# Overlapping one decode sequence's softmax tail with the next sequence's cache pages: a 25-slot page ring, early page loads and finer waits on the shared score bank

A Trainium2 kernel in raw Bass, reviewed for correctness before it was run.

## The reference

~~~python
import jax, jax.numpy as jnp
from jax import lax
import numpy as np
D_MODEL = 1024
BATCH = 1
SEQ = 512
DEPTH = 2
DEC_BATCH = 8
DEC_SEQ = 1
PAST_LEN = 2048
PAGE_SIZE = 128
N_MIXERS = 2
N_MLA_LAYERS = (DEPTH + 1) // 2
N_POOL_LAYERS = DEPTH // 2
EPS = 1e-6
N_HEADS = 8
QK_NOPE_DIM = 128
QK_ROPE_DIM = 64
V_HEAD_DIM = 128
Q_LORA_RANK = 384
KV_LORA_RANK = 256
CACHE_ROW = KV_LORA_RANK + QK_ROPE_DIM
ROPE_THETA = 10000.0
ATTN_SCALE = (QK_NOPE_DIM + QK_ROPE_DIM) ** -0.5
Q_BLOCK = 128
POOL_WINDOWS = (2, 4, 8, 16)
POOL_GROUPS = len(POOL_WINDOWS)
POOL_GROUP_DIM = D_MODEL // POOL_GROUPS
POOL_STATE_LEN = max(POOL_WINDOWS) - 1
PEER_HEADS = 8
PEER_N_KEYS = 128
PEER_N_EXPERTS = PEER_N_KEYS * PEER_N_KEYS
PEER_TOPK = 16
PEER_QUERY_DIM = 256
PEER_HALF = PEER_QUERY_DIM // 2
PEER_BLOCK = 128
PAGE_POOL_NUM = 5
PAGE_POOL_DEN = 4
kernel_name = 'hybrid_mla_pool_peer_adaln_step'
def rmsnorm(x, g):
    xf = x.astype(jnp.float32)
    y = xf * lax.rsqrt(jnp.mean(xf * xf, axis=-1, keepdims=True) + EPS)
    return (y * g.astype(jnp.float32)).astype(x.dtype)
def modulate(h, shift, scale):
    return h * (1 + scale[:, None, :]) + shift[:, None, :]
def adaln(c, w, b):
    return jnp.split(jax.nn.silu(c) @ w + b, 6, axis=-1)
def rope_tables(pos):
    inv = ROPE_THETA ** (-jnp.arange(0, QK_ROPE_DIM, 2, dtype=jnp.float32) / QK_ROPE_DIM)
    ang = pos.astype(jnp.float32)[:, None] * inv[None, :]
    return jnp.cos(ang), jnp.sin(ang)
def apply_rope(x, cos, sin):
    xf = x.astype(jnp.float32)
    x1, x2 = xf[..., :QK_ROPE_DIM // 2], xf[..., QK_ROPE_DIM // 2:]
    return jnp.concatenate([x1 * cos - x2 * sin, x1 * sin + x2 * cos], -1).astype(x.dtype)
def mla_project(h, pos, w_in, g_q_lat, g_kv_lat, w_uq, g_qn_nope, g_qn_rope, g_kn_rope):
    b, t, _ = h.shape
    z = h @ w_in
    cq = rmsnorm(z[..., :Q_LORA_RANK], g_q_lat)
    lat = rmsnorm(z[..., Q_LORA_RANK:Q_LORA_RANK + KV_LORA_RANK], g_kv_lat)
    cos, sin = rope_tables(pos)
    kr = apply_rope(rmsnorm(z[..., Q_LORA_RANK + KV_LORA_RANK:], g_kn_rope), cos, sin)
    q = (cq @ w_uq).reshape(b, t, N_HEADS, QK_NOPE_DIM + QK_ROPE_DIM)
    qn = rmsnorm(q[..., :QK_NOPE_DIM], g_qn_nope)
    qr = apply_rope(rmsnorm(q[..., QK_NOPE_DIM:], g_qn_rope), cos[:, None], sin[:, None])
    return qn, qr, lat, kr
def key_nope(lat, w_uk, g_kn_nope):
    return rmsnorm(jnp.einsum('...c,chd->...hd', lat, w_uk), g_kn_nope)
def mla_attend(qn, qr, kn, kr, lat, q_pos, k_pos, w_uv):
    s = (jnp.einsum('bqhd,bkhd->bhqk', qn, kn, preferred_element_type=jnp.float32)
         + jnp.einsum('bqhr,bkr->bhqk', qr, kr, preferred_element_type=jnp.float32)) * ATTN_SCALE
    s = jnp.where(k_pos[None, None, None, :] <= q_pos[None, None, :, None], s, -jnp.inf)
    p = jax.nn.softmax(s, axis=-1).astype(lat.dtype)
    ctx = jnp.einsum('bhqk,bkc->bqhc', p, lat)
    return jnp.einsum('bqhc,chv->bqhv', ctx, w_uv)
def mla_prompt(h, pos, w_in, g_q_lat, g_kv_lat, w_uq, w_uk, w_uv,
               g_qn_nope, g_qn_rope, g_kn_nope, g_kn_rope, w_out):
    b, s, _ = h.shape
    qn, qr, lat, kr = mla_project(h, pos, w_in, g_q_lat, g_kv_lat, w_uq, g_qn_nope, g_qn_rope, g_kn_rope)
    kn = key_nope(lat, w_uk, g_kn_nope)
    nqb = s // Q_BLOCK
    qn_b = qn.reshape(b, nqb, Q_BLOCK, N_HEADS, QK_NOPE_DIM).transpose(1, 0, 2, 3, 4)
    qr_b = qr.reshape(b, nqb, Q_BLOCK, N_HEADS, QK_ROPE_DIM).transpose(1, 0, 2, 3, 4)
    qp_b = pos.reshape(nqb, Q_BLOCK)
    def block(args):
        qn_i, qr_i, qp_i = args
        return mla_attend(qn_i, qr_i, kn, kr, lat, qp_i, pos, w_uv)
    o = lax.map(block, (qn_b, qr_b, qp_b))
    o = o.transpose(1, 0, 2, 3, 4).reshape(b, s, N_HEADS * V_HEAD_DIM)
    return o @ w_out, jnp.concatenate([lat, kr], -1)
def mla_sample(h, pos, cache, page_table, w_in, g_q_lat, g_kv_lat, w_uq, w_uk, w_uv,
               g_qn_nope, g_qn_rope, g_kn_nope, g_kn_rope, w_out):
    b, t, _ = h.shape
    qn, qr, lat, kr = mla_project(h, pos, w_in, g_q_lat, g_kv_lat, w_uq, g_qn_nope, g_qn_rope, g_kn_rope)
    new_rows = jnp.concatenate([lat, kr], -1)
    def one_seq(args):
        qn_i, qr_i, pages, rows_i = args
        past = cache[pages].reshape(-1, CACHE_ROW)
        rows = jnp.concatenate([past, rows_i.astype(past.dtype)], 0)
        lat_i, kr_i = rows[:, :KV_LORA_RANK], rows[:, KV_LORA_RANK:]
        kn_i = key_nope(lat_i, w_uk, g_kn_nope)
        k_pos = jnp.arange(rows.shape[0])
        return mla_attend(qn_i[None], qr_i[None], kn_i[None], kr_i[None], lat_i[None],
                          pos, k_pos, w_uv)[0]
    o = lax.map(one_seq, (qn, qr, page_table, new_rows))
    return o.reshape(b, t, N_HEADS * V_HEAD_DIM) @ w_out, new_rows
def pool_mixer(h, prefix, pos, w_pool, scale):
    b, t, _ = h.shape
    p = prefix.shape[1]
    ext = jnp.concatenate([prefix.astype(h.dtype), h], 1)
    extf = ext.astype(jnp.float32)
    cs = jnp.concatenate([jnp.zeros((b, 1, D_MODEL), jnp.float32), jnp.cumsum(extf, axis=1)], 1)
    end = cs[:, p + 1:p + 1 + t]
    parts = []
    for gi, w in enumerate(POOL_WINDOWS):
        ch = slice(gi * POOL_GROUP_DIM, (gi + 1) * POOL_GROUP_DIM)
        start = cs[:, p + 1 - w:p + 1 - w + t, ch]
        cnt = jnp.minimum(pos + 1, w).astype(jnp.float32)[None, :, None]
        parts.append((end[..., ch] - start) / cnt)
    d = (jnp.concatenate(parts, -1) - extf[:, p:]).astype(h.dtype)
    d = d.reshape(b, t, POOL_GROUPS, POOL_GROUP_DIM)
    y = jnp.einsum('btgc,gce->btge', d, w_pool).reshape(b, t, D_MODEL) * scale
    return y, ext[:, -POOL_STATE_LEN:]
def peer(h, w_q, subkeys, u, v):
    shp = h.shape
    flat = h.reshape(-1, D_MODEL)
    n = flat.shape[0]
    pad = (-n) % PEER_BLOCK
    blocks = jnp.pad(flat, ((0, pad), (0, 0))).reshape(-1, PEER_BLOCK, D_MODEL)
    def block(xb):
        q = (xb @ w_q).reshape(PEER_BLOCK, PEER_HEADS, 2, PEER_HALF)
        s = jnp.einsum('thpc,hpnc->thpn', q, subkeys).astype(jnp.float32)
        vals, idx = lax.top_k(s, PEER_TOPK)
        cand = (vals[:, :, 0, :, None] + vals[:, :, 1, None, :]).reshape(
            PEER_BLOCK, PEER_HEADS, PEER_TOPK * PEER_TOPK)
        best, ci = lax.top_k(cand, PEER_TOPK)
        i1 = jnp.take_along_axis(idx[:, :, 0], ci // PEER_TOPK, axis=-1)
        i2 = jnp.take_along_axis(idx[:, :, 1], ci % PEER_TOPK, axis=-1)
        e = (i1 * PEER_N_KEYS + i2).reshape(PEER_BLOCK, PEER_HEADS * PEER_TOPK)
        g = jax.nn.softmax(best, axis=-1).reshape(PEER_BLOCK, PEER_HEADS * PEER_TOPK)
        a = jax.nn.gelu(jnp.einsum('td,tkd->tk', xb, u[e]), approximate=False)
        return jnp.einsum('tk,tkd->td', (g * a).astype(xb.dtype), v[e])
    y = lax.map(block, blocks).reshape(-1, D_MODEL)[:n]
    return y.reshape(shp)
def setup_inputs(seed: int = 0) -> dict:
    key = jax.random.key(seed)
    ks = jax.random.split(key, 28)
    f32 = jnp.float32
    def nrm(k, shape, s):
        return jax.random.normal(k, shape, f32) * s
    def gain(k, shape):
        return 1.0 + 0.05 * jax.random.normal(k, shape, f32)
    n_pages = PAST_LEN // PAGE_SIZE
    n_used = DEC_BATCH * n_pages
    n_phys = (n_used * PAGE_POOL_NUM + PAGE_POOL_DEN - 1) // PAGE_POOL_DEN
    page_table = jax.random.permutation(ks[6], n_phys)[:n_used].reshape(DEC_BATCH, n_pages).astype(jnp.int32)
    L, A, P = DEPTH, N_MLA_LAYERS, N_POOL_LAYERS
    qk = QK_NOPE_DIM + QK_ROPE_DIM
    return {
        'x_prompt': nrm(ks[0], (BATCH, SEQ, D_MODEL), 1.0),
        'x_sample': nrm(ks[1], (DEC_BATCH, DEC_SEQ, D_MODEL), 1.0),
        'c_prompt': nrm(ks[2], (BATCH, D_MODEL), 1.0),
        'c_sample': nrm(ks[3], (DEC_BATCH, D_MODEL), 1.0),
        'cache_mla': nrm(ks[4], (A, n_phys, PAGE_SIZE, CACHE_ROW), 1.0),
        'state_pool': nrm(ks[5], (P, DEC_BATCH, POOL_STATE_LEN, D_MODEL), 1.0),
        'page_table': page_table,
        'norm_mix': gain(ks[7], (L, D_MODEL)),
        'norm_ffn': gain(ks[8], (L, D_MODEL)),
        'w_ada': nrm(ks[9], (L, D_MODEL, 6 * D_MODEL), 0.5 * D_MODEL ** -0.5),
        'b_ada': nrm(ks[10], (L, 6 * D_MODEL), 0.02),
        'w_mla_in': nrm(ks[11], (A, D_MODEL, Q_LORA_RANK + KV_LORA_RANK + QK_ROPE_DIM), D_MODEL ** -0.5),
        'g_q_lat': gain(ks[12], (A, Q_LORA_RANK)),
        'g_kv_lat': gain(ks[13], (A, KV_LORA_RANK)),
        'w_uq': nrm(ks[14], (A, Q_LORA_RANK, N_HEADS * qk), Q_LORA_RANK ** -0.5),
        'w_uk': nrm(ks[15], (A, KV_LORA_RANK, N_HEADS, QK_NOPE_DIM), KV_LORA_RANK ** -0.5),
        'w_uv': nrm(ks[16], (A, KV_LORA_RANK, N_HEADS, V_HEAD_DIM), KV_LORA_RANK ** -0.5),
        'g_qn_nope': gain(ks[17], (A, QK_NOPE_DIM)),
        'g_qn_rope': gain(ks[18], (A, QK_ROPE_DIM)),
        'g_kn_nope': gain(ks[19], (A, QK_NOPE_DIM)),
        'g_kn_rope': gain(ks[20], (A, QK_ROPE_DIM)),
        'w_mla_out': nrm(ks[21], (A, N_HEADS * V_HEAD_DIM, D_MODEL), (N_HEADS * V_HEAD_DIM) ** -0.5),
        'w_pool': nrm(ks[22], (P, POOL_GROUPS, POOL_GROUP_DIM, POOL_GROUP_DIM), POOL_GROUP_DIM ** -0.5),
        'pool_scale': gain(ks[23], (P, D_MODEL)),
        'w_peer_q': nrm(ks[24], (L, D_MODEL, PEER_HEADS * PEER_QUERY_DIM), D_MODEL ** -0.5),
        'peer_subkeys': nrm(ks[25], (L, PEER_HEADS, 2, PEER_N_KEYS, PEER_HALF), PEER_HALF ** -0.5),
        'peer_u': nrm(ks[26], (L, PEER_N_EXPERTS, D_MODEL), D_MODEL ** -0.5),
        'peer_v': nrm(ks[27], (L, PEER_N_EXPERTS, D_MODEL), PEER_HEADS ** -0.5),
    }
def reference(x_prompt, x_sample, c_prompt, c_sample, cache_mla, state_pool, page_table,
              norm_mix, norm_ffn, w_ada, b_ada, w_mla_in, g_q_lat, g_kv_lat, w_uq, w_uk, w_uv,
              g_qn_nope, g_qn_rope, g_kn_nope, g_kn_rope, w_mla_out, w_pool, pool_scale,
              w_peer_q, peer_subkeys, peer_u, peer_v):
    pos_p = jnp.arange(x_prompt.shape[1])
    pos_s = PAST_LEN + jnp.arange(x_sample.shape[1])
    xp, xs = x_prompt, x_sample
    rows_p, rows_s, pst_p, pst_s = [], [], [], []
    for l in range(DEPTH):
        sp = adaln(c_prompt, w_ada[l], b_ada[l])
        ss = adaln(c_sample, w_ada[l], b_ada[l])
        hp = modulate(rmsnorm(xp, norm_mix[l]), sp[0], sp[1])
        hs = modulate(rmsnorm(xs, norm_mix[l]), ss[0], ss[1])
        i = l // N_MIXERS
        if l % N_MIXERS == 0:
            mw = (w_mla_in[i], g_q_lat[i], g_kv_lat[i], w_uq[i], w_uk[i], w_uv[i],
                  g_qn_nope[i], g_qn_rope[i], g_kn_nope[i], g_kn_rope[i], w_mla_out[i])
            mp, r_p = mla_prompt(hp, pos_p, *mw)
            ms, r_s = mla_sample(hs, pos_s, cache_mla[i], page_table, *mw)
            rows_p.append(r_p)
            rows_s.append(r_s)
        else:
            zero_prefix = jnp.zeros((hp.shape[0], POOL_STATE_LEN, D_MODEL), hp.dtype)
            mp, st_p = pool_mixer(hp, zero_prefix, pos_p, w_pool[i], pool_scale[i])
            ms, st_s = pool_mixer(hs, state_pool[i], pos_s, w_pool[i], pool_scale[i])
            pst_p.append(st_p)
            pst_s.append(st_s)
        xp = xp + sp[2][:, None, :] * mp
        xs = xs + ss[2][:, None, :] * ms
        hp = modulate(rmsnorm(xp, norm_ffn[l]), sp[3], sp[4])
        hs = modulate(rmsnorm(xs, norm_ffn[l]), ss[3], ss[4])
        xp = xp + sp[5][:, None, :] * peer(hp, w_peer_q[l], peer_subkeys[l], peer_u[l], peer_v[l])
        xs = xs + ss[5][:, None, :] * peer(hs, w_peer_q[l], peer_subkeys[l], peer_u[l], peer_v[l])
    return (xp, xs, jnp.stack(rows_p), jnp.stack(rows_s), jnp.stack(pst_p), jnp.stack(pst_s))
_drawn_inputs = setup_inputs
def setup_inputs(seed=0):
    import zlib
    import numpy as np
    out = dict(_drawn_inputs(seed))
    spreads = {}
    factors = {'cache_mla': 4.049,
     'norm_ffn': 2.857,
     'g_q_lat': 8.0,
     'g_qn_nope': 8.0,
     'g_qn_rope': 8.0,
     'g_kn_nope': 8.0,
     'pool_scale': 3.859}
    for name, (base, spread) in spreads.items():
        noise = np.random.default_rng([zlib.crc32(name.encode()), seed]).standard_normal(out[name].shape)
        drawn = base * np.exp(spread * noise) if base else spread * noise
        out[name] = __import__('jax').numpy.asarray(drawn.astype(out[name].dtype))
    for name, factor in factors.items():
        out[name] = (out[name] * factor).astype(out[name].dtype)
    return out
~~~

## The kernel before

This version passed the check below.

Parts that the change does not touch are left out, as marked.

~~~python
from contextlib import ExitStack
import numpy as np
import concourse.bass as bass
from concourse import mybir
F32 = mybir.dt.float32
U32 = mybir.dt.uint32
I32 = mybir.dt.int32
ALU = mybir.AluOpType
ACT = mybir.ActivationFunctionType
AX_X = mybir.AxisListType.X
P = 128
D = 1024
DC = D // P
SEQ = 512
NT = SEQ // P
NS = 8
NC = NS + 1
PAST = 2048
PAGE = 128
NPG = PAST // PAGE
DEPTH = 2
EPS = 1e-6
NH = 8
NOPE, ROPE, VD = 128, 64, 128
QH = NOPE + ROPE
QL, KL = 384, 256
QLC, KLC = QL // P, KL // P
ROW = KL + ROPE
ZW = QL + KL + ROPE
SCALE = float(QH) ** -0.5
WINDOWS = (2, 4, 8, 16)
GD = D // 4
STATE = 15
PH = 8
NK = 128
TOPK = 16
PEER_HALF = 128
NQ = PH * 2
KK = PH * TOPK
NEG = -1.0e30
LOWEST = -3.0e38
GRP = 2
SLOTS = 8
HALF = P // 2
SROWS = PH * NS
WK = DC * 2 * NK + 2 * NK
ADA = 6 * D
UNIT = ADA // 4
UGRP = UNIT // 4
UROWS = 32
NSLICE = DC + 1
UNITS = DEPTH * 4
ADA_SLOTS = 4
def shape_constants():
# ... lines 55 to 59 left out
    for t in range(NT + 1):
        n = P if t < NT else NS
        rot[:n, t, 0] = np.tile(cos[t * P:t * P + n], 2)
        rot[:n, t, 1] = np.tile(sin[t * P:t * P + n], 2)
    i = np.arange(P)
    small = np.concatenate([
        np.eye(P), np.where(i[None, :] <= i[:, None], 0.0, NEG),
        (i[None, :SROWS] % NS == i[:, None]), (i[:, None] % NS == np.arange(NS)[None, :]),
        np.tile(np.arange(TOPK), (P, 1)), (i[:, None] % HALF == np.arange(HALF)[None, :]),
# ... lines 69 to 79 left out
def decoder_step(nc, T, O):
    ctx = ExitStack()
    with ctx:
        def sb(name, shape, dt=F32):
            return ctx.enter_context(nc.sbuf_tensor(name, shape, dt))
        sems = {}
        def sem(name):
            if name not in sems:
                sems[name] = ctx.enter_context(nc.semaphore(name))
            return sems[name]
        ada_rows = nc.dram_tensor("ada_rows", (DEPTH, NC, ADA), F32, kind="Internal").ap()
        W = 12240
# ... lines 92 to 120 left out
        w_ukT_at = pos[0]
        w_ukT = region(big, NH * KL, 16384).rearrange("p (h n) -> p h n", h=NH)
        w_out = ring[:, :, :]
        pos[0] = 0
        knT = region(work, NH * SEQ, W).rearrange("p (h n) -> p h n", h=NH)
        krT = region(work, SEQ, W)
        rows = region(work, (NT + 1) * ROW, W).rearrange("p (t n) -> p t n", t=NT + 1)
        latT = region(work, KLC * P, W).rearrange("p (c n) -> p c n", c=KLC)
        cqT = region(work, QLC * P, W).rearrange("p (c n) -> p c n", c=QLC)
# ... lines 130 to 134 left out
        ctxT = [region(work, KLC * P, W), cqT[:, 0:KLC, :].rearrange("p c n -> p (c n)")]
        rot = sb("rot", [P, 2, ROPE])
        spare = mod_smp[:, :, :].rearrange("p m n -> p (m n)")
        gain_all = spare[:, 0:ZW + QH + NOPE]
        sq = spare[:, ZW + QH + NOPE:ZW + QH + NOPE + NH * QH]
# ... lines 140 to 146 left out
        ada_stage = [pT[0][:, 0:UGRP], ring_all[:, ADA_SLOTS * UNIT + NH * QH:ADA_SLOTS * UNIT + NH * QH + UGRP]]
        ada_bank = lambda u: pb[u if u < 2 else 7]
        spread_groups = [(u, g) for u in range(2) for g in range(4)]
        SMP_GROUPS = 6
        def mod_pieces(u, g):
            at, end, out = u * UNIT + g * UGRP, u * UNIT + (g + 1) * UGRP, []
            while at < end:
                k_ = at // D
                stop = min(end, (k_ + 1) * D)
                out.append(((1, 0, 2)[k_], at - k_ * D, at - u * UNIT - g * UGRP, stop - at))
                at = stop
            return out
        rot_at = ZW + QH + NOPE + NH * QH
        rots = spare[:, rot_at:rot_at + NT * 2 * ROPE].rearrange("p (t a b) -> p t a b", t=NT, a=2)
        rot_of = lambda t: rots[:, t] if t < NT else rot[:, :, :]
        z_of = lambda t: z if t < NT else z_s
        h_of = lambda t: hbuf[:, 0, :] if t < NT else hbuf[:, 2, :]
        qs_of = lambda t: qs if t < NT else qs_s
        ks_of = lambda t: ks if t < NT else ks_s
        oT = hbuf[:, 2, :]
        latT_at = NH * SEQ + SEQ + (NT + 1) * ROW
        probs = [hT[:, 0:SEQ], hT[:, SEQ:2 * SEQ], work[:, latT_at:latT_at + SEQ]]
        score_bank = lambda h: pb[(0, 1, 3)[h % 3]]
        PGRP = 4
        HEAD_PARTS, HEAD_STEP = (3, 3, 0), (2, 2, 1)
        q_gain = tiny[:, 50:51]
        keep = sb("keep", [P, 256])
        own_dram = nc.dram_tensor("own_scores", (NS, NH), F32, kind="Internal").ap()
        cact = work[:, W - DC * UROWS - 80:W - 80].rearrange("p (c n) -> p c n", c=DC)
        q_abs = keep[:, 0:128].rearrange("p (c m) -> p c m", c=KLC)
        q_rot = keep[0:ROPE, 128:192]
        qnT_s = keep[:, 192:256]
        s_own = keep[0:1, 192:256]
        pos[0] = 0
        mod_ffn = region(work, 3 * D, W).rearrange("p (m n) -> p m n", m=3)
        h_keep = region(work, D, W)
        gain = h_keep
        diag = region(work, 2 * GRP * HALF, W).rearrange("p (b j n) -> p b j n", b=2, j=GRP)
        chosen = region(work, 2 * 2 * TOPK, W).rearrange("p (a k s) -> p a k s", a=2, k=2)
        work_slot = region(work, 2 * D, W)
        cached_all = region(work, 13 * ROW, W)
        cached_own = region(work, KL, W)
        mod_row = cached_all[:, 0:3 * D].rearrange("p (m n) -> p m n", m=3)
        gain_row = cached_all[:, 3 * D:4 * D]
        cached = [cached_all[:, g * ROW:(g + 1) * ROW] for g in range(13)]
        cached += [mod_smp[:, 2, g * ROW:(g + 1) * ROW] for g in range(3)]
        expert = [region(work, KK, W).bitcast(U32) for _ in range(NT)]
        gate = [region(work, KK, W) for _ in range(NT)]
        expert_s = region(work, TOPK // 2, W).bitcast(U32)
        gate_s = region(work, TOPK // 2, W)
        vals = region(work, 2 * TOPK, W)
        idx = region(work, 2 * TOPK, W).bitcast(U32)
        idxf2 = [region(work, 2 * TOPK, W)]
        best2 = [region(work, TOPK, W) for _ in range(2)]
        flat2 = [region(work, TOPK, W).bitcast(U32) for _ in range(2)]
        place = region(work, 4 * TOPK, W)
        e_side = region(work, 2 * TOPK, W)
        dots = region(work, 2 * GRP, W)
# ... lines 205 to 210 left out
        pos[0] = 2 * WK
        kss = region(big, NPG * NH, 16384)
        krn = region(big, NPG * NH, 16384)
        krt = region(big, NPG * NH, 16384)
        sc_s = region(big, (NPG + 1) * NH, 16384).rearrange("p (g h) -> p g h", g=NPG + 1)
        ps_s = region(big, (NPG + 1) * NH, 16384).rearrange("p (g h) -> p g h", g=NPG + 1)
        ctx_s = region(big, KLC * NH * NS, 16384).rearrange("p (c h s) -> p c h s", c=KLC, h=NH)
        oT_s = region(big, NH * NS, 16384)
        pages = region(big, NS * NPG, 16384)[0:1].bitcast(I32)
        idxf2 += [region(big, 2 * TOPK, 16384)]
        soft_n2 = [region(big, 4, 16384) for _ in range(2)]
# ... lines 222 to 240 left out
        value_early = {0: knT[:, :, 3 * P:4 * P], 1: knT[:, :, 2 * P:3 * P], 2: knT[:, :, 3 * P:4 * P]}
        value_bank = lambda t: (pb[4], pb[5]) if t < 2 else (pb[7], pb[5])
        gain_first = big[:, 2 * WK:2 * WK + D]
        w_out_late = [wk[(i + 1) % 2][:, 0:2 * D].rearrange("p (h n) -> p h n", h=2) for i in range(4)]
        ring_flat = ring[:, :, :].rearrange("p a n -> p (a n)")
        slot += [ring_flat[:, i * 2 * D:(i + 1) * 2 * D] for i in range(4)]
        hid_rep = mod_smp[:, 0:2, :]
        slot += [mod_mix[:, 0:2, :].rearrange("p a n -> p (a n)")]
        hid = [hbuf[:, 0, :], hbuf[:, 1, :], hbuf[:, 2, :], mod_mix[:, 2, :]]
# ... lines 250 to 252 left out
        pb = [ctx.enter_context(nc.psum_tensor(f"bank{i}", [P, 512], F32)) for i in range(8)]
        tokens = lambda t: P if t < NT else NS
        S0, S1 = 2 * NT, 2 * NT + 1
        order = [0, 1, 2, 3, 4, 5, 6, S0, 7, S1]
        TILE_TURNS, SMP_TURNS = KK // GRP, TOPK // GRP // 2
        opens = {}
        at_turn = []
        for i_, n_ in enumerate(order):
            opens[n_] = len(at_turn)
            at_turn += [(i_, n_, k_) for k_ in range(TILE_TURNS if n_ < S0 else SMP_TURNS)]
        TURNS = len(at_turn)
        FIRST = -35
        AHEAD = -21
        ADA_PLAN = (1, 3, 0, 0, 4, 3, 2, 2, 4, 4, 2, 3, 5, 2, 4, 4, 4, 2, 5)
        ranked_rows = lambda n: P if n < S0 else SROWS
        outs_of = lambda n: P if n < S0 else NS
        layer_of = lambda n: (n // NT) if n < S0 else n - S0
        tile_of = lambda n: n % NT if n < S0 else NT
        def head_turn(q, h):
            return (8 * h - 12 if h else -20, 54 + 9 * h, opens[2] + 19 + 12 * h, opens[4] + 19 + 12 * h)[q]
        PART_AT = ((0, 1, 2, 3, 4, 5, 6, 7), (0, 1, 2, 3, 4, 5, 7, 8), (0, 1, 2, 5, 6, 7, 10, 11), (0, 1, 2, 5, 6, 7, 10, 11))
        PARTS = ((0, 0), (0, 1), (0, 2), (1, 0), (1, 1), (1, 2), (0, 3), (1, 3))
# ... lines 275 to 287 left out
        mix_at = {4: opens[2], 6: opens[4]}
        ybank = lambda i: pb[4:6]
        busy = set(range(41, 46))
        for n_ in range(1, S0):
            busy |= set(range(opens[n_] - 2, opens[n_] + 1))
        for n_ in mix_at:
            busy |= set(range(mix_at[n_] + 3, mix_at[n_] + 14))
        page_turn, tail = {}, {}
        t_ = 2
        for r_ in range(NS):
            for g_ in range(NPG):
                while t_ in busy or t_ + 1 in busy:
                    t_ += 1
                page_turn[t_] = (r_, g_)
                t_ += 2
            tail[r_] = t_
            t_ += 7
        out_turn = max(tail[NS - 1] + 7, head_turn(3, PH - 1) + 1)
        assert out_turn + 10 < smp_open[S0], out_turn
        page_at = {page_turn[k]: k for k in page_turn}
        rank_turn = {ranks[k][0:2]: k for k in ranks if ranks[k][2] == 3}
        def pages_till(t):
            return sum(1 for k in page_turn if k < t)
        def scores_till(t):
            return sum(1 for q in range(NT) for h in range(PH) if head_turn(q, h) - 3 < t)
        def choices_till(t):
            return sum(1 for k in ranks if ranks[k][2] == 3 and ranks[k][0] < S0 and k + 1 < t)
        def hiddens_till(t):
            return sum(1 for n in norm_turn if norm_turn[n] + 1 < t)
# ... lines 317 to 338 left out
        def _(sp):
# ... lines 340 to 343 left out
            ld(hbuf[:, 0, 0:DC * NC].rearrange("p (c n) -> p c n", c=DC), T["cT"].rearrange("(c p) n -> p c n", p=P), "c_in")
            def mods(dst, l, first, who, n, norm, gain_=hT):
                for m, k in ((0, 1), (1, 0), (2, 2)):
                    cols = slice((first + k) * D, (first + k + 1) * D)
                    src = ada_rows[l, NC - 1, cols].partition_broadcast(n) if who == "prompt" else ada_rows[l, 0:NS, cols]
                    ld(dst[0:n, m, :], src, "mods_in")
                ld(gain_[0:n, :], norm.partition_broadcast(n), "mods_in")
            def sample_mods(l, first):
                for m, k in ((0, 1), (1, 0), (2, 2)):
                    ld(mod_smp[0:NS, m, :], ada_rows[l, 0:NS, (first + k) * D:(first + k + 1) * D], "smp_mods_in")
            def ada_slices(a, b):
                for n in range(a, b):
# ... lines 356 to 382 left out
            o = 0
            for a, size in (("g_q_lat", QL), ("g_kv_lat", KL), ("g_kn_rope", ROPE), ("g_qn_nope", NOPE), ("g_qn_rope", ROPE), ("g_kn_nope", NOPE)):
                ld(gain_all[:, o:o + size], T[a][0].partition_broadcast(P), "gains_in")
                o += size
# ... lines 387 to 400 left out
            for i, t in enumerate(mla_order):
# ... lines 402 to 405 left out
                else:
                    ld(O["rows_s"].rearrange("l b s n -> (l b s) n"), rows[0:NS, NT, :], "rows_out")
                if i == 2:
                    w.next("own_ready")
# ... lines 410 to 412 left out
                    ada_stored(UNITS)
                    ld(w_out, T["w_mla_out"][0].rearrange("(c p) n -> p c n", p=P), "out_w_in")
                if i == NT:
                    sp.wait_ge(sem("hT_ps"), NT + 1)
                    for m, k in ((0, 1), (1, 0)):
                        ld(mod_first[:, m, :], ada_rows[0, NC - 1, (3 + k) * D:(4 + k) * D].partition_broadcast(P), "first_in")
            def load_head(l, i, h):
                ld(wk[i % 2], T["wk"][l, h], f"wk_in{i % 2}")
            sp.wait_ge(sem("z_ps"), NT + 1)
            ld(gain_first, T["norm_ffn"][0].partition_broadcast(P), "first_in")
            load_head(0, 0, 0)
            sp.wait_ge(sem("first_set"), 1)
            def load_pages(r):
                for g in range(NPG):
                    page = sp.value_load(pages[0:1, r * NPG + g:r * NPG + g + 1], min_val=0, max_val=T["cache_mla"].shape[1] - 1)
                    ld(cached[g], T["cache_mla"][0, bass.ds(page, 1)].rearrange("a p n -> (a p) n"), f"page_in{g // PGRP}")
                ld(cached_own[0:1, :], O["rows_s"][0, r:r + 1, 0, 0:KL], f"page_in{NPG // PGRP}")
            def pooling_weights():
                ld(band.rearrange("p (k n) -> p k n", k=16), T["band"].rearrange("p (k n) -> p k n", k=16), "pool_in")
                ld(w_pool, T["w_pool"][0].rearrange("g (a p) n -> p (g a) n", p=P), "pool_in")
            def sample_rows(l, first, norm):
                for m, k in ((0, 1), (1, 0), (2, 2)):
                    ld(mod_row[0:NS, m, :], ada_rows[l, 0:NS, (first + k) * D:(first + k + 1) * D], "smp_mods_in")
                ld(gain_row[0:NS, :], norm.partition_broadcast(NS), "smp_mods_in")
            def turn(t):
                for q in range(NT):
                    for h in range(PH):
                        i = q * PH + h
                        if h >= 2 and t == head_turn(q, h - 2) - 2:
                            sp.wait_ge(sem("sco_ps"), i - 1)
                            load_head(q // 2, i, h)
                        if q and h < 2 and t == (40, opens[2] + 8, opens[4] + 8)[q - 1] + h:
                            sp.wait_ge(sem("sco_ps"), q * PH)
                            if q >= 2:
                                sp.wait_ge(sem("mix_w_free"), q - 1)
                            load_head(q // 2, i, h)
                for n in (S0, S1):
                    for h in range(PH):
                        i = NT * PH + (n - S0) * PH + h
                        if t == smp_open[n] + 2 + 3 * h:
                            if h >= 2:
                                sp.wait_ge(sem("smp_sco_ps"), (n - S0) * PH + h - 1)
                            elif n == S0:
                                sp.wait_ge(sem("smp_out_ps"), 5)
                            else:
                                sp.wait_ge(sem("mix_w_free"), 3)
                            load_head(layer_of(n), i, h)
                for r in range(1, NS):
                    if t == tail[r - 1] + 4:
                        sp.wait_ge(sem("ctx_ps"), r)
                        load_pages(r)
                if t == AHEAD:
                    sp.wait_ge(sem("o_ps"), 2 * NT)
                    load_head(0, 1, 1)
                if t == -5:
                    sp.wait_ge(sem("x_mixed"), NT)
                    ld(pages, T["page_table"].rearrange("(a s) g -> a (s g)", a=1), "table_in")
                    mods(mod_ffn, 0, 3, "prompt", P, T["norm_ffn"][0], gain)
                    sp.wait_ge(sem("rows_out"), 16 * (NT + 1))
                    sp.wait_ge(sem("own_out"), 16)
                    ld(s_own, own_dram.rearrange("(a s) h -> a (s h)", a=1), "own_in")
                    w.next("smp_clear")
                    w.next("table_in", 16)
                    load_pages(0)
                    ld(O["pst_s"][0, :, 0:STATE - 1, :], T["state_pool"][0, :, 1:STATE, :], "state_out")
                if t == 47:
                    sp.wait_ge(sem("hT2_ps"), NT)
                    w.next("mods_set")
                    for m, k in ((0, 1), (1, 0)):
                        ld(mod_ffn[:, m, :], ada_rows[1, NC - 1, (3 + k) * D:(4 + k) * D].partition_broadcast(P), "mods_in")
                    ld(gain, T["norm_ffn"][1].partition_broadcast(P), "mods_in")
                if t == 70:
                    w.next("mods_set")
                for n in mix_at:
                    if t == mix_at[n] - 2:
                        sp.wait_ge(sem("choice_set"), n // 2 * 2 * PH)
# ... lines 489 to 492 left out
                if t == out_turn - 2:
                    sp.wait_ge(sem("sco_ps"), NT * PH)
                    sp.wait_ge(sem("ctx_ps"), NS)
                    ld(w_uv_late, T["w_uv"][0].rearrange("(c p) h d -> p c (h d)", p=P), "smp_w_in0")
                    ld(mod_row[0:NS, 2, :], ada_rows[0, 0:NS, 2 * D:3 * D], "smp_gate_in")
# ... lines 498 to 533 left out
            for t in range(FIRST, TURNS):
                turn(t)
            sp.wait_ge(sem("x_routed"), len(order))
            ld(O["y_s"].rearrange("b s d -> (b s) d"), x_tok[0:NS, NT, :], "y_out")
            sp.wait_ge(sem("state_out"), 16)
# ... lines 539 to 541 left out
        def _(pe):
# ... lines 543 to 585 left out
            spread_mods(1)
            pe.wait_ge(sem("bc_act"), len(spread_groups))
            def transpose_h(t, hb):
                n = tokens(t)
# ... lines 590 to 688 left out
            def attend(t):
# ... lines 690 to 701 left out
                def probs_T(h):
                    w.next("p_norm")
                    for k in range(t + 1):
                        last = pe.transpose(pb[2 + h % 2 * 4][:, k * P:(k + 1) * P], probs[h % 3][:, k * P:(k + 1) * P], ident)
                    last.then_inc(sem("pT_ps"), 1)
                def head_out(h):
# ... lines 708 to 725 left out
            def mix_out(t, b):
                if t == 0 and b == 0:
                    w.next("out_w_in", 16)
                for h in range(NH):
                    if h % 4 == 0 and b == 0:
                        pe.wait_ge(sem(f"o_ready{h // 4}"), t + 1)
                    last = mm(pb[4 + b][:, :], oT[:, h * P:(h + 1) * P], w_out[:, h, b * 512:(b + 1) * 512],
# ... lines 733 to 749 left out
                if t < NT - 2:
                    project(t + 3)
                if t < NT - 3:
                    latents(t + 4)
            def turn_page(r, g):
                t = page_at[r, g] - 1
                no = r * NPG + g
                if g % PGRP == 0:
                    pe.wait_ge(sem(f"page_in{g // PGRP}"), 16 * PGRP * (r + 1))
                if no:
                    pe.wait_ge(sem("pageT"), no)
                for c in range(KLC):
                    pe.transpose(pb[7][:, c * P:(c + 1) * P], cached[g][:, c * P:(c + 1) * P], ident)
                pe.transpose(pb[7][0:ROPE, 2 * P:3 * P], cached[g][:, KL:ROW], ident).then_inc(sem("page_ps"), 1)
            def project_page(r, g):
                no = r * NPG + g
                pe.wait_ge(sem("pageT"), no + 1)
                if g == 0 and r:
                    pe.wait_ge(sem("ctx_ready"), r)
                at = g * 16
                for c in range(KLC):
                    mm(pb[6][:, at:at + 8], cachedT[:, c * P:(c + 1) * P], q_abs[:, c, r * NH:(r + 1) * NH],
                       start=(c == 0), stop=(c == KLC - 1), skip_group_check=True)
                mm(pb[6][:, at + 8:at + 16], cachedT[0:ROPE, 2 * P:3 * P], q_rot[:, r * NH:(r + 1) * NH],
                   start=True, stop=True, skip_group_check=True)
                project_half(r, g, 0)
            def project_half(r, g, half):
                no = r * NPG + g
                if no:
                    pe.wait_ge(sem(f"k_squares{half}"), no)
                pe.wait_ge(sem("hT2_ready"), hiddens_till(page_at[r, g]))
                for c in range(KLC):
                    last = mm(pb[2 + half][:, :], cachedT[:, c * P:(c + 1) * P], w_uk[:, c, half * 512:(half + 1) * 512],
                              start=(c == 0), stop=(c == KLC - 1))
                last.then_inc(sem(f"kk_ps{half}"), 1)
            def spread_max(r):
                pe.wait_ge(sem("s_max"), r + 1)
                pe.transpose(pb[6][0:NH, 0:P], tiny[:, 8:8 + NH], ident).then_inc(sem("max_ps"), 1)
            def spread_max2(r):
                pe.wait_ge(sem("max_diag"), r + 1)
                mm(pb[6][:, P:P + NH], ones[0:NH, :], tiny[0:NH, 16:16 + NH], start=True, stop=True).then_inc(sem("maxb_ps"), 1)
            def context(r):
                pe.wait_ge(sem("p_sum"), r + 1)
                mm(pb[6][0:NH, 144:145], tiny[:, 24:24 + NH], ones[:, 0:1], start=True, stop=True)
                pe.wait_ge(sem(f"page_in{NPG // PGRP}"), 16 * (r + 1))
                for g in range(NPG + 1):
                    last = mm(pb[6][0:NH, 160:160 + KL], ps_s[:, g, :], cached[g][:, 0:KL] if g < NPG else cached_own, start=(g == 0), stop=(g == NPG))
                last.then_inc(sem("ctx_ps"), 1)
            def context_cols(r):
                pe.wait_ge(sem("ctx_norm"), r + 1)
                pe.sem_inc(sem("wait_done"), 1)
                for c in range(KLC):
                    last = pe.transpose(pb[6][:, 432 + c * NH:432 + (c + 1) * NH], ctx_n[c][0:NH, :], ident[0:NH, 0:NH])
                last.then_inc(sem("ctx_cols"), 1)
            def sample_heads():
                pe.wait_ge(sem("ctx_ready"), NS)
                pe.wait_ge(sem("smp_w_in0"), 16)
                for h in range(NH):
                    for c in range(KLC):
                        last = mm(pb[6][:, h * NS:(h + 1) * NS], w_uv_late[:, c, h * VD:(h + 1) * VD], ctx_s[:, c, h, :],
                                  start=(c == 0), stop=(c == KLC - 1))
                last.then_inc(sem("smp_out_ps"), 1)
            def sample_out(i):
                if i == 0:
                    pe.wait_ge(sem("smp_o_ready"), 1)
                    pe.wait_ge(sem("k_squares1"), NS * NPG)
                pe.wait_ge(sem(f"smp_w_in{(i + 1) % 2}"), 16 * (i // 2 + 1 + i % 2))
                for b in range(2):
                    for h in range(2):
                        last = mm(pb[2 + b][0:NS, :], oT_s[:, (2 * i + h) * NS:(2 * i + h + 1) * NS], w_out_late[i][:, h, b * 512:(b + 1) * 512],
                                  start=(i == 0 and h == 0), stop=(i == 3 and h == 1))
                last.then_inc(sem("smp_out_ps"), 1)
            def pool(n):
# ... lines 823 to 832 left out
                for c in range(DC):
                    ch = slice(c * P, (c + 1) * P)
                    if s:
                        out = pb[2][:, c * NS:(c + 1) * NS]
                        mm(out, state[0:NS * STATE, ch], bd[0:NS * STATE, 3, c // 2, 0:NS], start=True, stop=False)
                        last = mm(out, hb[0:NS, ch], bd[0:NS, 3, c // 2, NS:2 * NS], start=False, stop=True)
                    else:
                        out = pb[2 + c // 4][:, c % 4 * P:(c % 4 + 1) * P]
                        if n > 4:
                            mm(out, (h_keep if n == 6 else hid[(n - 1) % 4])[:, ch], bd[:, 2, c // 2, :], start=True, stop=False)
                        last = mm(out, hb[:, ch], bd[:, min(n - 4, 1), c // 2, :], start=(n == 4), stop=True)
                last.then_inc(sem("dT_ps"), 1)
            def pool_map(n):
# ... lines 846 to 855 left out
                if n % 2:
                    w.mark(pe.transpose(pb[2][0:1, 0:1], ident[0:1, 0:1], ident[0:1, 0:1]), "mix_w_free")
            def hidden_T(n):
                m = outs_of(n)
# ... lines 860 to 1034 left out
        def _(act):
# ... lines 1036 to 1169 left out
            def copy_page(r, g):
                act.wait_ge(sem("page_ps"), r * NPG + g + 1)
                act.activation(cachedT[:, 0:256], pb[7][:, 0:256], ACT.Copy)
                act.activation(cachedT[0:ROPE, 256:384], pb[7][0:ROPE, 256:384], ACT.Copy).then_inc(sem("pageT"), 1)
            def square_page(r, g, half):
                act.wait_ge(sem(f"kk_ps{half}"), r * NPG + g + 1)
                for h in range(4):
                    k = pb[2 + half][:, h * NOPE:(h + 1) * NOPE]
# ... lines 1178 to 1180 left out
            def exp_scores(r):
                act.wait_ge(sem("s_shift"), r + 1)
                act.activation(ps_s[:, :, :], sc_s[:, :, :], ACT.Exp).then_inc(sem("ps_ready"), 1)
            def copy_sample_heads():
                act.wait_ge(sem("smp_out_ps"), 1)
# ... lines 1186 to 1348 left out
        def _(dve):
# ... lines 1350 to 1439 left out
            def own_scores():
# ... lines 1441 to 1448 left out
                d(tt(tiny[0:n, 40:48], tiny[0:n, 40:48], tiny[0:n, 32:40], ALU.add), "own_ready")
            def rank(n, h, part, between=lambda: None):
                l, m, no = layer_of(n), ranked_rows(n), rank_no(n, h)
                a = n % 2 if n < S0 else 0
                idxf, best, flat, soft_n = idxf2[n % 2], best2[n % 2], flat2[n % 2], soft_n2[n % 2]
                scores = sco[(n // 2 * PH + h) % 2] if n < S0 else sco[0]
                def step(ins):
                    return w.mark(ins, "rank_step")
                def need(at, plain=False):
                    dve.wait_ge(sem("rank_step"), at)
                    if plain:
# ... lines 1460 to 1565 left out
            def add_mixed(t):
                dve.wait_ge(sem("mix_ps"), t + 1)
                dve.sem_inc(sem("link_done"), 1)
                if t == 0:
                    dve.wait_ge(sem("bc_act"), len(spread_groups))
                    dve.sem_inc(sem("link_done"), 1)
                add_rows(t, mod_mix[:, 2, :], "x_mixed", pb[4:6])
# ... lines 1573 to 1593 left out
            d(ts(gqr, gqr, SCALE, None, ALU.mult))
            d(stt(sq[:, 0:NOPE], ident, 1.0, gqn, ALU.mult, ALU.mult, accum_out=q_gain))
            w.next("rot_in", 16, 2)
            rows_norm(0)
# ... lines 1598 to 1622 left out
            d(dve.memset(sc_s[:, :, :], LOWEST))
            d(dve.memset(cached_own, 0.0), "smp_clear")
            LINKS = 14
            def chain(r, start):
# ... lines 1627 to 1636 left out
            def final_scores(r):
                dve.wait_ge(sem("k_squares1"), r * NPG + NPG)
                if r == 0:
                    w.next("own_in", 16)
                e, at = chain(r, 0)
                e(ts(kss[:, :], kss[:, :], 1.0 / NOPE, EPS, ALU.mult, ALU.add))
                inverse_root(krn[:, :], kss[:, :], krt[:, :], e)
                both = pb[6][:, 0:256].rearrange("p (g a h) -> p g a h", g=NPG, a=2)
                e(tt(sc_s[:, 0:NPG, :], both[:, :, 0, :], krn[:, :].rearrange("p (g h) -> p g h", g=NPG), ALU.mult))
                e(tt(sc_s[:, 0:NPG, :], sc_s[:, 0:NPG, :], both[:, :, 1, :], ALU.add))
                e(ts(sc_s[0:1, NPG, :], s_own[:, r * NH:(r + 1) * NH], 1.0, None, ALU.mult))
                e(dve.tensor_reduce(tiny[:, 8:8 + NH], sc_s[:, :, :].rearrange("p g h -> p h g"), AX_X, ALU.max), "s_max")
                assert at[0] == LINKS
            def top(r):
                dve.wait_ge(sem("max_ps"), r + 1)
                dve.tensor_reduce(tiny[0:NH, 34:35], pb[6][0:NH, 0:P], AX_X, ALU.max).then_inc(sem("smp_tail"), 1)
                dve.wait_ge(sem("smp_tail"), r * 2 + 1)
                ts(tiny[0:NH, 16:24], ident[0:NH, 0:NH], tiny[0:NH, 34:35], None, ALU.mult).then_inc(sem("max_diag"), 1)
            def shift(r):
                dve.wait_ge(sem("maxb_ps"), r + 1)
                tt(sc_s[:, :, :], sc_s[:, :, :], pb[6][:, P:P + NH].unsqueeze(1).to_broadcast([P, NPG + 1, NH]), ALU.subtract)\
                    .then_inc(sem("s_shift"), 1)
            def sums(r):
                dve.wait_ge(sem("ps_ready"), r + 1)
                dve.tensor_reduce(tiny[:, 24:24 + NH], ps_s[:, :, :].rearrange("p g h -> p h g"), AX_X, ALU.add).then_inc(sem("p_sum"), 1)
            def contexts(r):
                dve.wait_ge(sem("ctx_ps"), r + 1)
                dve.reciprocal(tiny[0:NH, 32:33], pb[6][0:NH, 144:145]).then_inc(sem("smp_tail"), 1)
                dve.wait_ge(sem("smp_tail"), r * 2 + 2)
                for c in range(KLC):
                    last = ts(ctx_n[c][0:NH, :], pb[6][0:NH, 160 + c * P:160 + (c + 1) * P], tiny[0:NH, 32:33], None, ALU.mult)
                last.then_inc(sem("ctx_norm"), 1)
            def keep_context(r):
                dve.wait_ge(sem("ctx_cols"), r + 1)
                ts(ctx_s[:, :, :, r:r + 1].rearrange("p c h s -> p c (h s)"), pb[6][:, 432:432 + 2 * NH].rearrange("p (c h) -> p c h", c=KLC),
                   1.0, None, ALU.mult).then_inc(sem("ctx_ready"), 1)
            def add_sample():
                dve.wait_ge(sem("smp_out_ps"), 5)
# ... lines 1675 to 1704 left out
            def background(t):
                def weights():
                    if t >= 0:
                        expert_weights(t)
                if t in ranks and t > -15:
                    rank(*ranks[t], weights)
                else:
# ... lines 1712 to 1752 left out
                for r in range(NS):
                    if t == tail[r]:
                        final_scores(r)
                    if t == tail[r] + 1:
                        top(r)
                    if t == tail[r] + 2:
                        shift(r)
                    if t == tail[r] + 3:
                        sums(r)
                    if t == tail[r] + 5:
                        contexts(r)
                    if t == tail[r] + 6:
                        keep_context(r)
                if t == out_turn + 9:
                    add_sample()
                if t - 1 in ranks and ranks[t - 1][2] == 3:
                    place_choice(*ranks[t - 1][0:2])
            def expert_dots(t):
                n = at_turn[t][1]
                if n < S0 and at_turn[t][2] == 0:
                    dve.wait_ge(sem("spread_ps"), 2 * n + 2)
                    for half in range(2):
# ... lines 1775 to 1777 left out
                    dve.sem_inc(sem("link_done"), 1)
                if n >= S0 and at_turn[t][2] == 0:
                    dve.wait_ge(sem("rep_ready"), n - S0 + 1)
                    dve.sem_inc(sem("link_done"), 1)
# ... lines 1782 to 1796 left out
            for t in range(FIRST, TURNS):
                if t >= 0:
                    expert_dots(t)
                    i, n, k = at_turn[t]
                    if k == 0 and i:
                        routed(i - 1)
                background(t)
            routed(len(order) - 1)
_INS = ["x_prompt", "x_sample", "cache_mla", "state_pool", "page_table", "norm_mix", "norm_ffn", "w_ada", "b_ada", "w_mla_in",
        "g_q_lat", "g_kv_lat", "w_uq", "w_uk", "w_uv", "g_qn_nope", "g_qn_rope", "g_kn_nope", "g_kn_rope", "w_mla_out",
        "w_pool", "pool_scale"]
_OUTS = [("y_p", (1, SEQ, D)), ("y_s", (NS, 1, D)), ("rows_p", (1, 1, SEQ, ROW)), ("rows_s", (1, NS, 1, ROW)),
         ("pst_p", (1, 1, STATE, D)), ("pst_s", (1, NS, STATE, D))]
def kernel(**inputs):
    import concourse.bacc as bacc
    from concourse.bass_utils import run_bass_kernel_spmd
    nc = bacc.Bacc("TRN2", target_bir_lowering=False, num_devices=1)
    host = {name: np.ascontiguousarray(inputs[name]) for name in _INS}
    host["cT"] = np.ascontiguousarray(np.concatenate([inputs["c_sample"], inputs["c_prompt"]], axis=0).T)
    host["w_ukT"] = np.ascontiguousarray(np.transpose(inputs["w_uk"][0], (2, 1, 0)))
    heads = np.asarray(inputs["w_peer_q"]).reshape(DEPTH, DC, P, PH, 2 * NK)
    heads = np.transpose(heads, (0, 3, 2, 1, 4)).reshape(DEPTH, PH, P, DC * 2 * NK)
    keys = np.transpose(inputs["peer_subkeys"], (0, 1, 4, 2, 3)).reshape(DEPTH, PH, PEER_HALF, 2 * NK)
    host["wk"] = np.ascontiguousarray(np.concatenate([heads, keys], axis=-1))
    host["uv"] = np.ascontiguousarray(np.concatenate([inputs["peer_u"], inputs["peer_v"]], axis=-1))
    host.update(shape_constants())
    arrays, T, O = {}, {}, {}
    for name, a in host.items():
        arrays["in_" + name] = a
        T[name] = nc.dram_tensor("in_" + name, a.shape, mybir.dt.from_np(a.dtype), kind="ExternalInput").ap()
    for name, shape in _OUTS:
        O[name] = nc.dram_tensor("out_" + name, shape, F32, kind="ExternalOutput").ap()
# ... lines 1829 to 1832 left out
~~~

## The change

The change shortens the paged-attention phase for the eight decode sequences by letting the next sequence's pages start two turns after the turn where the previous sequence's tail starts, instead of seven. Nine extra page slots in `pages_ahead`, paid for by a smaller DMA scratch, turn the page store into a ring of 25. Nine pages of the next sequence are fetched before the current one finishes, and the other seven after its context product. The single wait on `ctx_ready` before a new sequence becomes a staged set of waits, so that score writes into bank 6 interleave with the tail's reads of that bank.

~~~diff
--- before.py
+++ after.py
@@ -166,12 +166,13 @@
         oT = hbuf[:, 2, :]
         latT_at = NH * SEQ + SEQ + (NT + 1) * ROW
         probs = [hT[:, 0:SEQ], hT[:, SEQ:2 * SEQ], work[:, latT_at:latT_at + SEQ]]
         score_bank = lambda h: pb[(0, 1, 3)[h % 3]]
-        PGRP = 4
+        PGRP, EARLY = 4, 9
         HEAD_PARTS, HEAD_STEP = (3, 3, 0), (2, 2, 1)
         q_gain = tiny[:, 50:51]
         keep = sb("keep", [P, 256])
+        pages_ahead = sb("pages_ahead", [P, 3 * D])
         own_dram = nc.dram_tensor("own_scores", (NS, NH), F32, kind="Internal").ap()
         cact = work[:, W - DC * UROWS - 80:W - 80].rearrange("p (c n) -> p c n", c=DC)
         q_abs = keep[:, 0:128].rearrange("p (c m) -> p c m", c=KLC)
         q_rot = keep[0:ROPE, 128:192]
@@ -187,10 +188,12 @@
         cached_all = region(work, 13 * ROW, W)
         cached_own = region(work, KL, W)
         mod_row = cached_all[:, 0:3 * D].rearrange("p (m n) -> p m n", m=3)
         gain_row = cached_all[:, 3 * D:4 * D]
-        cached = [cached_all[:, g * ROW:(g + 1) * ROW] for g in range(13)]
-        cached += [mod_smp[:, 2, g * ROW:(g + 1) * ROW] for g in range(3)]
+        page_slots = [cached_all[:, g * ROW:(g + 1) * ROW] for g in range(13)]
+        page_slots += [mod_smp[:, 2, g * ROW:(g + 1) * ROW] for g in range(3)]
+        page_slots += [pages_ahead[:, g * ROW:(g + 1) * ROW] for g in range(EARLY)]
+        cached = lambda r, g: page_slots[(r * NPG + g) % len(page_slots)]
         expert = [region(work, KK, W).bitcast(U32) for _ in range(NT)]
         gate = [region(work, KK, W) for _ in range(NT)]
         expert_s = region(work, TOPK // 2, W).bitcast(U32)
         gate_s = region(work, TOPK // 2, W)
@@ -300,9 +303,9 @@
                     t_ += 1
                 page_turn[t_] = (r_, g_)
                 t_ += 2
             tail[r_] = t_
-            t_ += 7
+            t_ += 2
         out_turn = max(tail[NS - 1] + 7, head_turn(3, PH - 1) + 1)
         assert out_turn + 10 < smp_open[S0], out_turn
         page_at = {page_turn[k]: k for k in page_turn}
         rank_turn = {ranks[k][0:2]: k for k in ranks if ranks[k][2] == 3}
@@ -421,13 +424,14 @@
             sp.wait_ge(sem("z_ps"), NT + 1)
             ld(gain_first, T["norm_ffn"][0].partition_broadcast(P), "first_in")
             load_head(0, 0, 0)
             sp.wait_ge(sem("first_set"), 1)
-            def load_pages(r):
-                for g in range(NPG):
+            def load_pages(r, first, end):
+                for g in range(first, end):
                     page = sp.value_load(pages[0:1, r * NPG + g:r * NPG + g + 1], min_val=0, max_val=T["cache_mla"].shape[1] - 1)
-                    ld(cached[g], T["cache_mla"][0, bass.ds(page, 1)].rearrange("a p n -> (a p) n"), f"page_in{g // PGRP}")
-                ld(cached_own[0:1, :], O["rows_s"][0, r:r + 1, 0, 0:KL], f"page_in{NPG // PGRP}")
+                    ld(cached(r, g), T["cache_mla"][0, bass.ds(page, 1)].rearrange("a p n -> (a p) n"), f"page_in{g // PGRP}")
+                if end == NPG:
+                    ld(cached_own[0:1, :], O["rows_s"][0, r:r + 1, 0, 0:KL], f"page_in{NPG // PGRP}")
             def pooling_weights():
                 ld(band.rearrange("p (k n) -> p k n", k=16), T["band"].rearrange("p (k n) -> p k n", k=16), "pool_in")
                 ld(w_pool, T["w_pool"][0].rearrange("g (a p) n -> p (g a) n", p=P), "pool_in")
             def sample_rows(l, first, norm):
@@ -457,11 +461,15 @@
                             else:
                                 sp.wait_ge(sem("mix_w_free"), 3)
                             load_head(layer_of(n), i, h)
                 for r in range(1, NS):
-                    if t == tail[r - 1] + 4:
+                    if t == tail[r - 1] - 8:
+                        if r >= 2:
+                            sp.wait_ge(sem("ctx_ps"), r - 1)
+                        load_pages(r, 0, EARLY)
+                    if t == tail[r - 1] + 5:
                         sp.wait_ge(sem("ctx_ps"), r)
-                        load_pages(r)
+                        load_pages(r, EARLY, NPG)
                 if t == AHEAD:
                     sp.wait_ge(sem("o_ps"), 2 * NT)
                     load_head(0, 1, 1)
                 if t == -5:
@@ -472,9 +480,9 @@
                     sp.wait_ge(sem("own_out"), 16)
                     ld(s_own, own_dram.rearrange("(a s) h -> a (s h)", a=1), "own_in")
                     w.next("smp_clear")
                     w.next("table_in", 16)
-                    load_pages(0)
+                    load_pages(0, 0, NPG)
                     ld(O["pst_s"][0, :, 0:STATE - 1, :], T["state_pool"][0, :, 1:STATE, :], "state_out")
                 if t == 47:
                     sp.wait_ge(sem("hT2_ps"), NT)
                     w.next("mods_set")
@@ -758,15 +766,23 @@
                     pe.wait_ge(sem(f"page_in{g // PGRP}"), 16 * PGRP * (r + 1))
                 if no:
                     pe.wait_ge(sem("pageT"), no)
                 for c in range(KLC):
-                    pe.transpose(pb[7][:, c * P:(c + 1) * P], cached[g][:, c * P:(c + 1) * P], ident)
-                pe.transpose(pb[7][0:ROPE, 2 * P:3 * P], cached[g][:, KL:ROW], ident).then_inc(sem("page_ps"), 1)
+                    pe.transpose(pb[7][:, c * P:(c + 1) * P], cached(r, g)[:, c * P:(c + 1) * P], ident)
+                pe.transpose(pb[7][0:ROPE, 2 * P:3 * P], cached(r, g)[:, KL:ROW], ident).then_inc(sem("page_ps"), 1)
             def project_page(r, g):
                 no = r * NPG + g
                 pe.wait_ge(sem("pageT"), no + 1)
-                if g == 0 and r:
-                    pe.wait_ge(sem("ctx_ready"), r)
+                if r:
+                    gone = page_at[r, g] - tail[r - 1]
+                    if gone >= 7:
+                        pe.wait_ge(sem("ctx_ready"), r)
+                    elif gone >= 5:
+                        pe.wait_ge(sem("ctx_norm"), r)
+                    elif gone >= 3:
+                        pe.wait_ge(sem("s_shift"), r)
+                    else:
+                        pe.wait_ge(sem("max_diag"), r)
                 at = g * 16
                 for c in range(KLC):
                     mm(pb[6][:, at:at + 8], cachedT[:, c * P:(c + 1) * P], q_abs[:, c, r * NH:(r + 1) * NH],
                        start=(c == 0), stop=(c == KLC - 1), skip_group_check=True)
@@ -783,22 +799,24 @@
                               start=(c == 0), stop=(c == KLC - 1))
                 last.then_inc(sem(f"kk_ps{half}"), 1)
             def spread_max(r):
                 pe.wait_ge(sem("s_max"), r + 1)
-                pe.transpose(pb[6][0:NH, 0:P], tiny[:, 8:8 + NH], ident).then_inc(sem("max_ps"), 1)
+                pe.transpose(pb[6][0:NH, 2 * P:3 * P], tiny[:, 8:8 + NH], ident).then_inc(sem("max_ps"), 1)
             def spread_max2(r):
                 pe.wait_ge(sem("max_diag"), r + 1)
                 mm(pb[6][:, P:P + NH], ones[0:NH, :], tiny[0:NH, 16:16 + NH], start=True, stop=True).then_inc(sem("maxb_ps"), 1)
             def context(r):
                 pe.wait_ge(sem("p_sum"), r + 1)
                 mm(pb[6][0:NH, 144:145], tiny[:, 24:24 + NH], ones[:, 0:1], start=True, stop=True)
                 pe.wait_ge(sem(f"page_in{NPG // PGRP}"), 16 * (r + 1))
                 for g in range(NPG + 1):
-                    last = mm(pb[6][0:NH, 160:160 + KL], ps_s[:, g, :], cached[g][:, 0:KL] if g < NPG else cached_own, start=(g == 0), stop=(g == NPG))
+                    last = mm(pb[6][0:NH, 160:160 + KL], ps_s[:, g, :], cached(r, g)[:, 0:KL] if g < NPG else cached_own, start=(g == 0), stop=(g == NPG))
                 last.then_inc(sem("ctx_ps"), 1)
             def context_cols(r):
                 pe.wait_ge(sem("ctx_norm"), r + 1)
                 pe.sem_inc(sem("wait_done"), 1)
+                if r:
+                    pe.wait_ge(sem("ctx_ready"), r)
                 for c in range(KLC):
                     last = pe.transpose(pb[6][:, 432 + c * NH:432 + (c + 1) * NH], ctx_n[c][0:NH, :], ident[0:NH, 0:NH])
                 last.then_inc(sem("ctx_cols"), 1)
             def sample_heads():
@@ -1648,9 +1666,9 @@
                 e(dve.tensor_reduce(tiny[:, 8:8 + NH], sc_s[:, :, :].rearrange("p g h -> p h g"), AX_X, ALU.max), "s_max")
                 assert at[0] == LINKS
             def top(r):
                 dve.wait_ge(sem("max_ps"), r + 1)
-                dve.tensor_reduce(tiny[0:NH, 34:35], pb[6][0:NH, 0:P], AX_X, ALU.max).then_inc(sem("smp_tail"), 1)
+                dve.tensor_reduce(tiny[0:NH, 34:35], pb[6][0:NH, 2 * P:3 * P], AX_X, ALU.max).then_inc(sem("smp_tail"), 1)
                 dve.wait_ge(sem("smp_tail"), r * 2 + 1)
                 ts(tiny[0:NH, 16:24], ident[0:NH, 0:NH], tiny[0:NH, 34:35], None, ALU.mult).then_inc(sem("max_diag"), 1)
             def shift(r):
                 dve.wait_ge(sem("maxb_ps"), r + 1)
@@ -1809,9 +1827,9 @@
          ("pst_p", (1, 1, STATE, D)), ("pst_s", (1, NS, STATE, D))]
 def kernel(**inputs):
     import concourse.bacc as bacc
     from concourse.bass_utils import run_bass_kernel_spmd
-    nc = bacc.Bacc("TRN2", target_bir_lowering=False, num_devices=1)
+    nc = bacc.Bacc("TRN2", target_bir_lowering=False, num_devices=1, dynamic_dma_scratch_size=4096)
     host = {name: np.ascontiguousarray(inputs[name]) for name in _INS}
     host["cT"] = np.ascontiguousarray(np.concatenate([inputs["c_sample"], inputs["c_prompt"]], axis=0).T)
     host["w_ukT"] = np.ascontiguousarray(np.transpose(inputs["w_uk"][0], (2, 1, 0)))
     heads = np.asarray(inputs["w_peer_q"]).reshape(DEPTH, DC, P, PH, 2 * NK)
~~~

## The check

The check is the build for the chip, then a run in the instruction-level simulator with its race detector on. The run must end, and the outputs must be finite and agree with the reference within bounds. The ways it can end:

A. it passes
B. a data race: two accesses to the same memory (SBUF, PSUM or DRAM) that nothing orders, a PSUM bank conflict among them
C. a semaphore race: a wait that different increments can meet, or an increment or clear that is not ordered with a wait and can change what the wait sees
D. deadlock or hang: instructions wait on each other for ever, whether the build finds the cycle, the simulator stops, or the run times out
E. NaN or inf turns up in an output or on the way
F. wrong values: finite, but they differ from the reference by more than the check allows
G. a read of memory that was never written or still holds another tile's data, or an access out of bounds
H. the build refuses the kernel: no space, an operand or instruction that the hardware rules do not allow, or a check of the builder such as low-precision accumulation
I. the chip stops the program with an error

## The review, before the run

**Page slots.** `cached(r, g)` is `(16r+g) % 25`.
- The early load (r, 0..8) replaces (r-2, 7..15), whose last reader is `context(r-2)`. `sp.wait_ge(sem("ctx_ps"), r - 1)` covers it. For r=1 the slots are fresh.
- The late load (r, 9..15) replaces (r-1, 0..6) and is covered by `ctx_ps >= r`. `cached_own` moves with the late half.
- 9 × 320 = 2880 columns fit in 3072. Every slot is fully written before it is read.

**Space.** `pages_ahead` takes 12288 bytes per partition. Cutting the scratch to 4096 frees that amount if its default is 16 KiB, the size the Trainium skill's SBUF page gives. The gathers should still fit the smaller ring, though this cannot be proved from the listing.

**Schedule.** From `busy`, the tails are 34, 77, 111, 160, 197, 231, 280, 314. `out_turn` is 360, set by the heads. New pages fall at `gone` = 2, 4, 6, then at least 8.

**Bank 6.**
- Page g writes columns 16g..16g+15. Pages 0 to 2 stay below column 48. The tail uses 128:136, 144, 160:416, 256:384 and 432:448, and page 8 arrives at least 16 turns later, so no values are overwritten.
- The waits `max_diag`, `s_shift`, `ctx_norm`, `ctx_ready` separate project writes from DVE reads if PE issues `project_page` before the tail step of the same turn. That order is in omitted lines. The thresholds 3, 5, 7 agree with it.

**`kss`.** ACT overwrites it only after `project_page(r,0)`, which follows `max_diag`. By then `final_scores(r-1)` is complete. `ps_s`, `sc_s` and `ctx_n` keep their old ordering.

**Page semaphores: the least trusted place.** `page_in0..3` are shared by all sequences, and PE waits for `16 * PGRP * (r + 1)`. Before, every load for r followed `ctx_ps >= r`, hence followed all PE page waits of r-1. Now the early load adds to `page_in0`, `page_in1` and `page_in2` at SP turn `tail[r-1] - 8`, gated only by `ctx_ps >= r-1`. Turn numbers do not synchronise SP with PE. Only other SP waits can, mainly `sco_ps` at `head_turn - 2`, which `scores_till` suggests corresponds to PE turn `head_turn - 3`.

| r | SP early load | last visible PE sync | PE `page_in2` wait of r-1 |
|---|---|---|---|
| 1 | 26 | 25 | 17 |
| 2 | 69 | 60 | 57 |
| 3 | 103 | 96 | 94 |
| 4 | 152 | 144 | 143 |
| 5 | 189 | 180 | 177 |
| 6 | 223 | 204 | 214 |
| 7 | 272 | about 263 (`mix_w_free`) | 248 |

For r=6, the last q=2 head load is at SP turn 205, and the next visible one is at 264. `ctx_ps >= 5` is already met at PE turn 201. SP can therefore run straight to 223 and issue sequence 6's pages 0..8.

Meanwhile PE has not yet waited for sequence 5's `page_in1 >= 384` (turn 206) or `page_in2 >= 384` (turn 214). Sequence 6 adds 64 to `page_in1` and 16 to `page_in2`. Either threshold can then be reached by a mixture of two sequences' DMAs while one of sequence 5's pages is still outstanding.

The Trainium skill's DMA page warns that DMAs in flight on one semaphore can fill each other's count, and that sharing a queue does not order their completion. In practice sequence 5's data probably landed long before, so wrong values are unlikely. A detector that demands unambiguous increments should object. A wait in the omitted SP lines could close the gap.

**Deadlock.** The reachable staged waits depend on DVE work from an earlier turn. The added `ctx_ready` wait in `context_cols` is met one sequence earlier. No cycle is visible.

A 0.33, B 0.12, C 0.42, D 0.04, E 0.01, F 0.02, G 0.02, H 0.03, I 0.01

Forecast: C

## The result

The version failed with a semaphore race.

~~~text
SemaphoreRace: PE (I-7068) waits for semaphore $171 page_in1 >= 384, which can be met by SP (I-1515) (incremented it to 336), SP (I-1529) (incremented it to 352), SP (I-1543) (incremented it to 368), SP (I-1557) (incremented it to 384) and also by SP (I-1529) (incremented it to 352), SP (I-1543) (incremented it to 368), SP (I-1557) (incremented it to 384), SP (I-1746) (incremented it to 400): on hardware the wait may pass after either.
~~~

## The repair

A later version passed the same check. Against the failing version:

~~~diff
--- before.py
+++ after.py
@@ -459,18 +459,19 @@
                             elif n == S0:
                                 sp.wait_ge(sem("smp_out_ps"), 5)
                             else:
                                 sp.wait_ge(sem("mix_w_free"), 3)
                             load_head(layer_of(n), i, h)
                 for r in range(1, NS):
                     if t == tail[r - 1] - 8:
                         if r >= 2:
                             sp.wait_ge(sem("ctx_ps"), r - 1)
+                        sp.wait_ge(sem("page_ps"), (r - 1) * NPG + EARLY)
                         load_pages(r, 0, EARLY)
                     if t == tail[r - 1] + 5:
                         sp.wait_ge(sem("ctx_ps"), r)
                         load_pages(r, EARLY, NPG)
                 if t == AHEAD:
                     sp.wait_ge(sem("o_ps"), 2 * NT)
                     load_head(0, 1, 1)
                 if t == -5:
                     sp.wait_ge(sem("x_mixed"), NT)
~~~

## Why

**The fault.** The page semaphores `page_in0` to `page_in3` are shared by all eight sequences, and PE tells the sequences apart only by count: `pe.wait_ge(sem(f"page_in{g // PGRP}"), 16 * PGRP * (r + 1))`. That needs sequence r-1's loads of a group to have landed before a load of sequence r adds to it; here the proof of that is PE having passed sequence r-1's wait on the group.

The kernel before kept that order. `load_pages(r)` followed `sp.wait_ge(sem("ctx_ps"), r)`. PE increments `ctx_ps` in `context(r-1)`, which comes after all of sequence r-1's page waits.

The change moves pages 0..8 forward to `if t == tail[r - 1] - 8:` and guards them with `sp.wait_ge(sem("ctx_ps"), r - 1)`. That guard protects the slots, whose last reader is `context(r-2)`. It does not protect the counts. It is also the threshold SP already met one step earlier, at the late load of sequence r-1, so it orders nothing new. These nine loads add 64 to `page_in0`, 64 to `page_in1` and 16 to `page_in2`.

**The arithmetic of the message.** The value 384 is 16 * 4 * 6, so the waiter is PE's `turn_page(5, 4)`. The increments to 336, 352, 368 and 384 are sequence 5's pages 4 to 7. The increment to 400 (I-1746) is sequence 6's page 4. If page (5, 4) is late, the other three plus page (6, 4) also make 384.

**Why sequence 6.** The tails are 197 for sequence 4 and 231 for sequence 5.
- Sequence 5's pages run every two turns from 199. `turn_page(5, 4)` therefore falls at PE turn 206, after `context(4)` at about turn 201.
- The late load of sequence 5, at SP turn 202, has already waited for `ctx_ps` 5.
- At SP turn 205 the head load waits for `sco_ps` 22, which by `scores_till` belongs to PE turn 204.
- The next head load in SP is at turn 264.

SP can thus reach turn 223 and issue sequence 6's early pages while PE stands before turn 206. `page_in0` escapes, because `turn_page(5, 0)` at PE turn 198 precedes `context(4)`.

**The repair.** Its only added line is `sp.wait_ge(sem("page_ps"), (r - 1) * NPG + EARLY)`. PE increments `page_ps` once at the end of each `turn_page`. For r = 6 the threshold is 89, so pages 0 to 8 of sequence 5 have been transposed. Page 8 is the first of group 2. PE has therefore passed sequence 5's waits on `page_in0`, `page_in1` and `page_in2`, exactly the groups that the early load touches. The late load still waits for `ctx_ps` r, which covers groups 2 and 3.

This cures the fault rather than silencing the check: an increment of sequence r can no longer stand in for one of sequence r-1. It added no cycle: the later version ran to its end, and the loads of pages 0 to 11 of sequence r-1, for which PE waits up to `turn_page(r-1, 8)`, stand earlier in SP's order.

The repair leaves the 25-slot ring, the staged waits in `project_page`, the moved maximum columns and the scratch size as they were. The later version passed with them, so none of them caused the failure.

**Not settled.** The tool stopped at one wait. The run does not show whether later sequences, or `page_in2` in this one, would also have been reported.

## On a chip

It could do harm on a chip: PE could pass the wait and transpose page (5, 4) before its data had landed, giving finite but wrong attention for that sequence. The Trainium skill's page "DMA: Bandwidth & Descriptors" reports this effect on trn2 for DMAs in flight that share one semaphore. The code issues sequence 5's page at SP turn 189 and sequence 6's at turn 223, so the stale read is probably rare, but no chip run is shown.

## The review in hindsight

The review named the cause and the right letter. The deciding step was "Turn numbers do not synchronise SP with PE", followed by a table that set each early load against the last visible wait that holds SP. That left r=6 as the open row, with sequence 5's `page_in1 >= 384` at PE turn 206, the very wait the tool reported.

It separated the two jobs of the guard: `ctx_ps >= r-1` was accepted for slot reuse and then tested again for the counts, where it fails. It also judged correctly that the checker would object; its view that wrong values are unlikely was not tested by the run.

A quicker route was in the code. The early load's threshold repeats the one SP met at the late load of the sequence before, so that guard orders nothing new.

## What to carry to other kernels

When a load is moved earlier, check its guard twice: once for the buffer it overwrites, and once for the semaphore it increments. Where a consumer tells successive batches apart by the count of one shared semaphore, the old batch's increments must all have arrived before the new batch adds to it; check what proves that, for example the consumer having passed the old batch's wait. Turn numbers in a schedule order nothing between engines, so trace the last real wait that holds the issuing engine back. In the repair a wait on the consumer's own progress counter restored the order; check that its threshold lies past the old batch's wait on every semaphore that the moved loads increment.
